# A change to a kernel

A Trainium2 kernel in Tile. Each change is traced through the code before it is run; then its result is given, and at the end why.

## The inputs

From the reference program:

~~~python
D_MODEL = 1024
BATCH = 1
SEQ = 256
DEPTH = 1
HEAD_DIM = 64
N_HEADS_MOBA = 8
N_HEADS_SB = 8
MOBA_WIDTH = N_HEADS_MOBA * HEAD_DIM
SB_WIDTH = N_HEADS_SB * HEAD_DIM
N_BRANCHES = 2
IN_WIDTH = 3 * MOBA_WIDTH + 3 * SB_WIDTH + N_BRANCHES * D_MODEL
MOBA_BLOCK = 256
MOBA_TOPK = 3
MOBA_Q_CHUNK = 16
SB_Q_BLOCK = 128
D_FF = 2816
CONV_WIDTH = 3
REL_BUCKETS = 32
REL_MAX_DIST = 128
NORM_EPS = 1e-6
NEG_INF = -1e30
kernel_name = 'hybrid_moba_stickbreaking_convffn_block'
_drawn_inputs = setup_inputs
def setup_inputs(seed: int = 0) -> dict:
    key = jax.random.key(seed)
    ks = jax.random.split(key, 16)
    f32 = jnp.float32
    nrm = lambda k, shp, sc: jax.random.normal(k, shp, f32) * sc
    return {
        'x': nrm(ks[0], (BATCH, SEQ, D_MODEL), 1.0),
        'c': nrm(ks[1], (BATCH, D_MODEL), 1.0),
        'w_ada': nrm(ks[2], (DEPTH, D_MODEL, 6 * D_MODEL), D_MODEL ** -0.5),
        'b_ada': nrm(ks[3], (DEPTH, 6 * D_MODEL), 0.02),
        'g_mix': 1.0 + nrm(ks[4], (DEPTH, D_MODEL), 0.05),
        'w_in': nrm(ks[5], (DEPTH, D_MODEL, IN_WIDTH), D_MODEL ** -0.5),
        'w_br_moba': nrm(ks[6], (DEPTH, MOBA_WIDTH, D_MODEL), MOBA_WIDTH ** -0.5),
        'w_br_sb': nrm(ks[7], (DEPTH, SB_WIDTH, D_MODEL), SB_WIDTH ** -0.5),
        'w_out': nrm(ks[8], (DEPTH, D_MODEL, D_MODEL), D_MODEL ** -0.5),
        'rel_bias': nrm(ks[9], (N_HEADS_MOBA, REL_BUCKETS), 0.5),
        'g_ffn': 1.0 + nrm(ks[10], (DEPTH, D_MODEL), 0.05),
        'w_up': nrm(ks[11], (DEPTH, D_MODEL, 2 * D_FF), D_MODEL ** -0.5),
        'w_conv': nrm(ks[12], (DEPTH, CONV_WIDTH, 2 * D_FF), CONV_WIDTH ** -0.5),
        'b_conv': nrm(ks[13], (DEPTH, 2 * D_FF), 0.02),
        'w_down': nrm(ks[14], (DEPTH, D_FF, D_MODEL), D_FF ** -0.5),
        'g_final': 1.0 + nrm(ks[15], (D_MODEL,), 0.05),
    }
def setup_inputs(seed=0):
    import zlib
    import numpy as np
    out = dict(_drawn_inputs(seed))
    spreads = {}
    factors = {'b_conv': 4.883}
    for name, (base, spread) in spreads.items():
        noise = np.random.default_rng([zlib.crc32(name.encode()), seed]).standard_normal(out[name].shape)
        drawn = base * np.exp(spread * noise) if base else spread * noise
        out[name] = __import__('jax').numpy.asarray(drawn.astype(out[name].dtype))
    for name, factor in factors.items():
        out[name] = (out[name] * factor).astype(out[name].dtype)
    return out
~~~

## The kernel

This version passes the check below. Parts that the changes do not touch are left out, as marked.

~~~python
import math
from contextlib import ExitStack
import concourse.bass as bass
import concourse.tile as tile
from concourse import mybir
from concourse.masks import make_identity
from concourse._compat import with_exitstack
F32 = mybir.dt.float32
F32R = mybir.dt.float32r
AF = mybir.ActivationFunctionType
ALU = mybir.AluOpType
AX = mybir.AxisListType
PSUM = bass.MemoryType.PSUM
DRAM = bass.MemoryType.DRAM
P = 128
D = 1024
KT = D // P
S = 256
NT = S // P
HD = 64
NH = 8
HW = NH * HD
NHP = NH // 2
DFF = 2816
NF = DFF // P
BUCKETS = 32
MAXD = 128
EPS = 1e-6
NEG = -1e30
def bucket_ranges():
    half = BUCKETS // 2
    def bucket(n):
        if n < half:
            return n
        v = half + int(math.log(n / half) / math.log(MAXD / half) * (BUCKETS - half) + 1e-9)
        return min(v, BUCKETS - 1)
    out = {}
    for n in range(S):
        b = bucket(n)
        lo, hi = out.get(b, (n, n))
        out[b] = (min(lo, n), max(hi, n))
    return out
@with_exitstack
def block_kernel(ctx: ExitStack, tc: tile.TileContext, x, c, w_ada, b_ada, g_mix, w_in, w_br_moba,
# ... lines 45 to 50 left out
    start = ExitStack()
    start.enter_context(tc.manual_schedule())
    const = ctx.enter_context(tc.tile_pool(name="const", bufs=1))
    rawp = ctx.enter_context(tc.tile_pool(name="rawp", bufs=3))
    whp = ctx.enter_context(tc.tile_pool(name="whp", bufs=6))
    wlp = ctx.enter_context(tc.tile_pool(name="wlp", bufs=6))
    adap = ctx.enter_context(tc.tile_pool(name="adap", bufs=2))
    small = ctx.enter_context(tc.tile_pool(name="small", bufs=2))
    mm = ctx.enter_context(tc.tile_pool(name="mm", bufs=3, space=PSUM))
    pp = ctx.enter_context(tc.tile_pool(name="pp", bufs=1, space=PSUM))
    sm = ctx.enter_context(tc.tile_pool(name="sm", bufs=4, space=PSUM))
    dram = ctx.enter_context(tc.tile_pool(name="dram", bufs=1, space=DRAM))
    att_scope, st_scope = ExitStack(), ExitStack()
    attb = att_scope.enter_context(tc.tile_pool(name="attb", bufs=1))
    toep = attb.tile([P, NH, S], F32, tag="gb", name="toep")
    st = st_scope.enter_context(tc.tile_pool(name="st", bufs=1))
    def bank(pool, name):
        return pool.tile([P, 512], F32, tag="bank", name=name)
    def slot(tag, shape, dtype, name):
        return const.tile(shape, dtype, tag=tag, name=name)
    cr = const.tile([KT, P], F32, name="cr")
    nc.sync.dma_start(cr, c.rearrange("o (r p) -> (o r) p", p=P))
    xs = []
    for t in range(NT):
        xt = slot(f"x{t}", [P, D], F32, f"x{t}")
        nc.scalar.dma_start(xt, x[t * P:(t + 1) * P, :])
        xs.append(xt)
    nc.scalar.preload_act_table_set("natural_log_exp_and_others")
    ones = const.tile([P, P], F32, name="ones")
    nc.vector.memset(ones, 1.0)
    neghalf = const.tile([P, 1], F32, name="neghalf")
    nc.vector.memset(neghalf, -0.5)
    ident = const.tile([P, P], F32, name="ident")
    nc.gpsimd.affine_select(ident, ones, pattern=[[1, P]], base=0, channel_multiplier=-1,
                            compare_op=ALU.is_equal, fill=0.0)
    ca = const.tile([P, KT], F32, name="ca")
    ce = const.tile([P, KT], F32, name="ce")
    cps = bank(sm, "cps")
    nc.tensor.transpose(cps[:, :KT], cr, ident[:KT, :KT])
    nc.scalar.activation(ce, cps[:, :KT], AF.Exp, scale=-1.0)
    nc.vector.tensor_scalar(ce, ce, 1.0, None, op0=ALU.add)
    nc.vector.reciprocal(ce, ce)
    nc.vector.tensor_mul(ca, ce, cps[:, :KT])
    cw = const.tile([P, KT, 32], F32, name="cw")
# ... lines 95 to 97 left out
    def warm_up(n):
        for _ in range(n):
            nc.tensor.matmul(warm[:, 0:P], ones, ident, start=True, stop=True)
    warm_up(12)
    def rstd_of(ss, name):
        ms = small.tile([P, 1], F32, tag="ms", name=f"ms_{name}")
        if ss.shape[1] == 2:
            nc.vector.tensor_add(ms, ss[:, 0:1], ss[:, 1:2])
            nc.vector.tensor_scalar(ms, ms, 1.0 / D, EPS, op0=ALU.mult, op1=ALU.add)
        else:
            nc.vector.tensor_scalar(ms, ss, 1.0 / D, EPS, op0=ALU.mult, op1=ALU.add)
        r = small.tile([P, 1], F32, tag="rstd", name=f"rstd_{name}")
        nc.gpsimd.tensor_tensor(r, ms, neghalf, op=ALU.pow)
        return r
    def raw_tile(name):
        return rawp.tile([P, 2048], F32, tag="raw", name=f"raw_{name}")
    def split_hi(t, a, name):
        wh = whp.tile([P, 1024], F32R, tag="wh", name=f"wh_{name}")
        nc.scalar.copy(wh, t[:, a:a + 1024])
        return wh
    def split_lo(t, a, name, wh, eng):
        wl = wlp.tile([P, 1024], F32R, tag="wl", name=f"wl_{name}")
        eng.tensor_sub(wl, t[:, a:a + 1024], wh.bitcast(F32))
        return wl
    def hilo(hi, lo, src_, scale=None):
        if scale is None:
            nc.scalar.copy(hi, src_)
            nc.vector.tensor_sub(lo, src_, hi.bitcast(F32))
        else:
            nc.scalar.activation(hi, src_, AF.Copy, scale=scale)
            nc.vector.scalar_tensor_tensor(lo, src_, scale, hi.bitcast(F32), op0=ALU.mult,
                                           op1=ALU.subtract)
    def hilo2(hi, lo, src_, scale=None):
        if scale is None:
            nc.scalar.copy(hi, src_)
        else:
            nc.scalar.activation(hi, src_, AF.Copy, scale=scale)
        yield 1
        if scale is None:
            nc.vector.tensor_sub(lo, src_, hi.bitcast(F32))
        else:
            nc.vector.scalar_tensor_tensor(lo, src_, scale, hi.bitcast(F32), op0=ALU.mult, op1=ALU.subtract)
    def tiles(*ts):
        def at(k):
            for t in ts:
                if k < t.shape[1]:
                    return t[:, k, :]
                k -= t.shape[1]
        return at
    def mm3(ps, xh, xl, k, t, wh, wl, c0, first, last):
        sl = slice(t * P, (t + 1) * P)
        n = ps.shape[-1]
        for i, (sx, w) in enumerate(((xh, wh), (xh, wl), (xl, wh))):
            nc.tensor.matmul(ps, sx(k)[:, sl], w[:, c0:c0 + n], start=first and i == 0, stop=last and i == 2)
    PAIRS, RAWS = 6, 3
    class Stage:
        def __init__(self, nm, kts, loader, xh, xl, finish, fm=False, half=False):
            self.half, self.cols = half, 256 if half else 512
            self.nm, self.kts, self.loader = nm, kts, loader
            self.xh, self.xl, self.finish = xh, xl, finish
            self.fm = fm
            self.ps = [None] * NT
    class Stream:
        def __init__(self):
            self.units, self.raws = [], []
            self.banks, self.four = 0, False
            self.loaded = self.split_ = self.high = 0
            self.look = lambda u: (u + 2, u + 2)
            self.left, self.w = {}, {}
            self.events = 0
            self.on_pool = ()
        def add(self, st):
            first = len(self.units)
            per, each = 2048 // st.cols, 1024 // st.cols
            for k0 in range(0, st.kts, per):
                n = min(per, st.kts - k0)
                self.raws.append((st, k0, n, len(self.units)))
                for kk in range(0, n, each):
                    self.left[len(self.units)] = NT
                    self.units.append((st, k0 + kk, len(self.raws) - 1, kk))
            return range(first, len(self.units))
        def add_two(self, sts):
            first = len(self.units)
            self.raws.append((sts[0], 0, 8, first))
            for i, st in enumerate(sts):
                self.left[len(self.units)] = NT
                self.units.append((st, 0, len(self.raws) - 1, 4 * i))
            return range(first, first + 2)
        def ahead(self, u):
            while self.loaded < len(self.raws) and self.loaded < RAWS + self.raw_done():
                st, k0, n, _ = self.raws[self.loaded]
                t = raw_tile(f"{st.nm}_{k0}")
                st.loader(t[:, :n * st.cols].rearrange("p (k f) -> p k f", f=st.cols), k0, n)
                self.w[("raw", self.loaded)] = t
                self.loaded += 1
            oldest = min((v for v, l in self.left.items() if l), default=len(self.units))
            last = min(len(self.units), oldest + PAIRS)
            high, low = self.look(u)
            if self.high < last and self.high <= high and self.units[self.high][2] < self.loaded:
                st, k0, ri, kk = self.units[self.high]
                self.w[self.high] = (split_hi(self.w[("raw", ri)], kk * st.cols, f"{st.nm}_{k0}"),)
                self.high += 1
                if high > low:
                    return True
            if self.split_ < self.high and self.split_ <= low:
                st, k0, ri, kk = self.units[self.split_]
                wh = self.w[self.split_][0]
                self.w[self.split_] = wh, split_lo(self.w[("raw", ri)], kk * st.cols, f"{st.nm}_{k0}", wh,
                                                   nc.gpsimd if self.split_ in self.on_pool else nc.vector)
                self.split_ += 1
                return True
            return False
        def raw_done(self):
            return self.units[self.split_][2] if self.split_ < len(self.units) else len(self.raws)
        def bank(self, name):
            self.banks += self.four
            return bank(pp if self.four and self.banks % 4 == 0 else mm, name)
        def mm(self, t, u):
            st, k0, _, _ = self.units[u]
            while self.ahead(u):
                pass
            w = self.w[u]
            if st.half:
                return self.mm_half(u, w)
            if t is None:
                return self.mm_fm(u, w)
            if k0 == 0:
                st.ps[t] = self.bank(f"ps_{st.nm}_{t}")
            for kk in range(2):
                mm3(st.ps[t], st.xh, st.xl, k0 + kk, t, w[0], w[1], kk * 512, k0 + kk == 0, k0 + kk == st.kts - 1)
            self.left[u] -= 1
            if k0 + 2 == st.kts:
                tasks.append([0, st.finish(t, st.ps[t])])
            self.events += 1
            tick()
        def mm_halves(self, us):
            for half in range(2):
                for u in us:
                    while self.ahead(u):
                        pass
                    st, k0, _, _ = self.units[u]
                    if k0 == 0:
                        st.ps[1] = (st.ps[1] or []) + [self.bank(f"ps_{st.nm}_1{half}")]
                    for kk in range(2):
                        mm3(st.ps[1][half][:, 0:256], st.xh, st.xl, k0 + kk, 1, *self.w[u], kk * 512 + half * 256,
                            k0 + kk == 0, k0 + kk == st.kts - 1)
                    if k0 + 2 == st.kts:
                        run(st.finish(1, [p_[:, 0:256] if i == half else None for i, p_ in enumerate(st.ps[1])]))
                    if half:
                        self.left[u] -= 1
                        self.events += 1
                        tick()
        def mm_fm(self, u, w):
            st, k0, _, _ = self.units[u]
            first, last = k0 == 0, k0 + 2 == st.kts
            prods = [(kk, sx, wi) for kk in range(2) for sx, wi in ((st.xh, w[0]), (st.xh, w[1]), (st.xl, w[0]))]
            if first:
                st.ps = [None, None]
            def product(n, f):
                kk, sx, wi = prods[n]
                nc.tensor.matmul(st.ps[f // 2][:, f % 2 * S:(f % 2 + 1) * S],
                                 wi[:, kk * 512 + f * P:kk * 512 + (f + 1) * P], sx(k0 + kk),
                                 start=first and n == 0 and f % 2 == 0, stop=last and n == 5 and f % 2 == 1)
            for half in range(2):
                if first:
                    st.ps[half] = self.bank(f"ps_{st.nm}_{half}")
                if first or last:
                    for n in range(6):
                        for f in (2 * half, 2 * half + 1):
# ... lines 267 to 271 left out
                self.left[u] -= 1
                if last:
                    tasks.append([0, st.finish(None, (half, st.ps[half]))])
                self.events += 1
                tick()
        def mm_half(self, u, w):
            st, k0, _, _ = self.units[u]
            first, last = k0 == 0, k0 + 4 == st.kts
            if first:
                st.ps = self.bank(f"ps_{st.nm}")
            for kk in range(4):
                for n, (sx, wi) in enumerate(((st.xh, w[0]), (st.xh, w[1]), (st.xl, w[0]))):
                    x_, cols = sx(k0 + kk), wi[:, kk * 256:(kk + 1) * 256]
                    for f in range(2):
                        a = slice(f * P, (f + 1) * P)
                        nc.tensor.matmul(st.ps[:, f * S:(f + 1) * S], cols[:, a] if st.fm else x_[:, a],
                                         x_ if st.fm else cols, start=first and kk == n == f == 0,
                                         stop=last and kk == 3 and n == 2 and f == 1)
                if kk % 2:
                    self.left[u] -= 1
                    if last and kk == 3:
                        tasks.append([0, st.finish(None, st.ps)])
                    self.events += 1
                    tick()
    by_hand = [True]
    def pin(ins):
        return ins if by_hand[0] else tc.keep_in_program_order(ins)
    tasks = []
    def tick():
        for task in list(tasks):
            task[0] -= 1
            if task[0] < 0:
                try:
                    task[0] = (next(task[1]) or 1) - 1
                except StopIteration:
                    tasks.remove(task)
    def drain():
        while tasks:
            tick()
    def spawn(gen, delay=0):
        tasks.append([delay, gen])
    stream = Stream()
    def together(us):
        for u in us:
            st_ = stream.units[u][0]
            for t in (None,) if st_.fm or st_.half else range(NT):
                stream.mm(t, u)
    def staggered(us, lag, ends=False):
        us = list(us)
        for i in range(len(us) + lag):
            if ends and i >= lag:
                if i < len(us):
                    stream.mm_halves(us[i - lag:i - lag + 1])
                elif i == len(us):
                    stream.mm_halves(us[i - lag:])
            elif i >= lag:
                stream.mm(1, us[i - lag])
            if i < len(us):
                stream.mm(0, us[i])
    def columns(wv, c0, w=512):
        def loader(dst, k0, n):
            nc.sync.dma_start(dst, wv[k0 * P:(k0 + n) * P, c0:c0 + w].rearrange("(k p) f -> p k f", p=P))
        return loader
    xT = st.tile([P, KT, S], F32, name="xT")
    def square(t):
        sq = slot(f"xn{t}", [P, D], F32, f"sq{t}")
        ss = small.tile([P, 1], F32, tag="ss1", name=f"ss1_{t}")
        nc.scalar.activation(sq, xs[t], AF.Square, accum_out=ss)
        return ss
    def turn(t, ss):
        r = rstd_of(ss, f"n1_{t}")
        for half in range(2):
            sl = slice(half * 512, (half + 1) * 512)
            nc.vector.tensor_scalar(xs[t][:, sl], xs[t][:, sl], r, None, op0=ALU.mult)
        tps = [bank(mm, f"xt{t}{half}") for half in range(2)]
        for j in range(KT):
            nc.tensor.transpose(tps[j // 4][:, j % 4 * P:(j % 4 + 1) * P], xs[t][:, j * P:(j + 1) * P], ident)
        return tps
    def put_xT(t, tps, copy):
        for half in range(2):
            copy(xT[:, 4 * half:4 * half + 4, t * P:(t + 1) * P], tps[half].rearrange("p (a b) -> p a b", a=4))
    hh = slot("hh", [P, KT, S], F32R, "hh")
    hl = slot("hl", [P, KT, S], F32R, "hl")
    rrow = slot("row2", [NH, 512], F32, "rrow")
    rdram = dram.tile([NH, 512], F32, name="rdram")
    trif = slot("trif", [P, P], F32, "trif")
    def bias_rows():
        nc.gpsimd.memset(rrow, NEG)
        for b, (n0, n1) in bucket_ranges().items():
            n = n1 - n0 + 1
            nc.gpsimd.tensor_copy(rrow[:, 255 - n1:256 - n0], rb[:, b:b + 1].to_broadcast([NH, n]))
        nc.gpsimd.dma_start(rdram, rrow)
        nc.gpsimd.affine_select(trif, ones, pattern=[[-1, P]], base=0, channel_multiplier=1,
                                compare_op=ALU.is_ge, fill=0.0)
    def bias_load():
        nc.sync.dma_start(toep, bass.AP(tensor=rdram.tensor, offset=rdram.offset,
                                          ap=[[1, P], [512, NH], [1, S]]))
    onesr = const.tile([P, P], F32R, name="onesr")
    tri = const.tile([P, P], F32R, name="tri")
    QA, KA, VA, QB, KB, VB, GA, GB = 0, 512, 1024, 1536, 2048, 2560, 3072, 4096
# ... lines 372 to 374 left out
    def ada_load(j):
        ads[j] = st.tile([P, 2, KT, P], F32, tag="ada", name=f"ada{j}", bufs=4)
        for i in range(2):
            c0 = i * D + j * P
            nc.sync.dma_start(ads[j][:, i, :, :], w_ada[:, c0:c0 + P].rearrange("(k p) f -> p k f", p=P))
    def win_load(j):
        wws[j] = raw_tile(f"wA{j}")
        nc.sync.dma_start(wws[j][:, :1536], w_in[j * P:(j + 1) * P, QA:QA + 1536])
    def row_sums(j):
        cs = bank(sm, f"cs_{j}")
        for k in range(KT):
            g = slice(k % 4 * 32, k % 4 * 32 + 32)
            nc.tensor.matmul(cs[g, 0:S].rearrange("p (i f) -> p i f", i=2), cw[:, k, :], ads[j][:, :, k, :],
                             start=k < 4, stop=k >= 4)
        row = small.tile([P, S], F32, tag="acc0", name=f"row_{j}")
        nc.vector.tensor_copy(row, cs[:, 0:S])
        return row
    def column_sums(j, row):
        ps = bank(sm, f"h1_{j}")
        for i in range(2):
            nc.tensor.matmul(ps[:, i:i + 1], row[:, i * P:(i + 1) * P], ones[:, 0:1], start=i == 0, stop=i == 1)
        return ps
    def products(j, wp):
        def qk(n, f):
            nc.tensor.matmul(psqk[f // 2][:, f % 2 * S:(f % 2 + 1) * S], wp[0][n == 2][:, f * P:(f + 1) * P],
                             (hh, hl, hh)[n][:, j, :], start=j == 0 and n == 0 and f % 2 == 0,
                             stop=j == KT - 1 and n == 2 and f % 2 == 1)
        def v(n, t):
            nc.tensor.matmul(psv[t], (hh, hl, hh)[n][:, j, t * P:(t + 1) * P], wp[1][n == 2][:, 0:512],
                             start=j == 0 and n == 0, stop=j == KT - 1 and n == 2)
        if j == KT - 1:
            for b in (0, 2, 1, 3):
# ... lines 407 to 422 left out
    def run(gen, n=None):
        while n is None or n > 0:
            if next(gen, gen) is gen:
                return
            n = None if n is None else n - 1
    def modulated(j, ps):
        ab = small.tile([P, 2], F32, tag="ab", name=f"ab_{j}")
        nc.scalar.activation(ab[:, 0:1], ps[:, 1:2], AF.Identity, bias=bg[:, j:j + 1], scale=gmix[:, j:j + 1])
        nc.scalar.activation(ab[:, 1:2], ps[:, 0:1], AF.Identity, bias=vc[:, j:j + 1])
        nc.scalar.activation(hh[:, j, :], xT[:, j, :], AF.Identity, bias=ab[:, 1:2], scale=ab[:, 0:1])
        return ab
    def h_lo(j, ab):
        hf = small.tile([P, 512], F32, tag="hf", name=f"hf_{j}", bufs=3)[:, :S]
        nc.vector.tensor_scalar(hf, xT[:, j, :], ab[:, 0:1], ab[:, 1:2], op0=ALU.mult, op1=ALU.add)
        nc.vector.tensor_sub(hl[:, j, :], hf, hh[:, j, :].bitcast(F32))
# ... lines 438 to 441 left out
    rb = const.tile([NH, BUCKETS], F32, name="rb")
# ... lines 443 to 453 left out
    vc = const.tile([P, 108], F32, name="vc")
    nc.scalar.copy(vc, vps[:, :108])
    b1 = const.tile([P, 48], F32, name="b1")
    nc.vector.tensor_scalar(b1, vc[:, 0:48], 1.0, None, op0=ALU.add)
    gmix, gffn, bconv = vc[:, 48:56], vc[:, 56:64], vc[:, 64:108]
    bg = const.tile([P, KT], F32, name="bg")
# ... lines 460 to 464 left out
    def w_parts(j):
        wh = [whp.tile([P, 1024], F32R, tag="wh", name=f"wh{x_}{j}") for x_ in "AB"]
        wl = [wlp.tile([P, 1024], F32R, tag="wl", name=f"wl{x_}{j}") for x_ in "AB"]
        def hi(i, a, n):
            nc.scalar.copy(wh[i][:, a:a + n], wws[j][:, i * 1024 + a:i * 1024 + a + n])
        def lo(i, a, n):
            nc.vector.tensor_sub(wl[i][:, a:a + n], wws[j][:, i * 1024 + a:i * 1024 + a + n],
                                 wh[i][:, a:a + n].bitcast(F32))
        return list(zip(wh, wl)), hi, lo
# ... lines 474 to 510 left out
    att = att_scope.enter_context(tc.tile_pool(name="att", bufs=1, reuse_waits="tile"))
    aw = att_scope.enter_context(tc.tile_pool(name="aw", bufs=1, reuse_waits="tile"))
    def tokens(tp, n, back):
        tp = tp[:, 0:n * P].rearrange("p (a b) -> p a b", a=n)
        return tp[:, :, ::-1] if back else tp
    class QK:
        def __init__(self):
            self.q, self.k = {}, {}
        def place(self, tile_, at, what, pairs, ps, back=False):
            for i, hp in enumerate(pairs):
                getattr(self, what)[hp] = tile_[:, at + i, :], tile_[:, KT // 2 + at + i, :]
            n = len(pairs)
            yield from hilo2(*(tile_[:, m:m + n, :].rearrange("p a (b c) -> p (a b) c", c=P)
                               for m in (at, KT // 2 + at)), tokens(ps, 2 * n, back), 0.125 if what == "q" else None)
    def v_operand(nm):
        vh = att.tile([P, NT, HW], F32R, tag="vh", name=f"{nm}h")
        vl = att.tile([P, NT, HW], F32R, tag="vl", name=f"{nm}l")
        def put(t, ps):
            yield from hilo2(vh[:, t, :], vl[:, t, :], ps)
        return vh, vl, put
    def pv(ph, pl, vh, vl, hp, oh, ol, nm):
# ... lines 532 to 537 left out
        for i, (v, p_) in enumerate(seq):
            nc.tensor.matmul(o[:, :, P:S], v[:, 1, cols], p_[:, :, S:S + P], start=False, stop=i == 2)
        yield 1
        halves = [(slice(h * HD, (h + 1) * HD), po[h * HD:(h + 1) * HD, h * S:(h + 1) * S]) for h in range(2)]
# ... lines 542 to 546 left out
    def pair_scores(kind, hp, qk, blocks, nm):
        (qh, ql), (kh, kl) = qk.q[hp], qk.k[hp]
        ps = [bank(sm, f"{nm}_{2 * hp + e}") for e in range(2)]
        for q, k, cs in blocks:
            for i, (q_, k_) in enumerate(((qh, kh), (qh, kl), (ql, kh))):
                for e in range(2):
                    rows = slice(e * HD, (e + 1) * HD)
                    a, b = (q_[rows, q], k_[rows, k]) if kind == "q" else (k_[rows, k], q_[rows, q])
                    nc.tensor.matmul(ps[e][:, cs], a, b, start=i == 0, stop=i == 2)
        return ps
    W = S + P
    parts = (slice(0, S), slice(S, W))
    def pair_tile(tag, nm, dtype=F32):
        return aw.tile([P, 2, W], dtype, tag=tag, name=nm, bufs=2 if tag in ("zs", "ph") else 1)
    def moba_pair(hp, qk, v, oh, ol):
# ... lines 562 to 564 left out
        mx = small.tile([P, 4], F32, tag="mx", name=f"mx_{hp}")
        su = small.tile([P, 4], F32, tag="su", name=f"su_{hp}")
        each = [(e, i, cs, slice(2 * e + i, 2 * e + i + 1)) for e in range(2) for i, cs in enumerate(parts)]
        for e, i, cs, m in each:
            nc.vector.tensor_tensor_reduce(sb[:, e, cs], ps[e][:, cs], toep[:, 2 * hp + e, i * P:S], 1.0, NEG, ALU.add,
                                           ALU.max, mx[:, m])
        nc.vector.tensor_scalar(mx, mx, -1.0, None, op0=ALU.mult)
# ... lines 572 to 582 left out
        for e in range(2):
            tp = bank(sm, f"pt_{hp}{e}")
            for i, c0 in enumerate((S, 0, P)):
                nc.tensor.transpose(tp[:, i * P:(i + 1) * P], sb[:, e, c0:c0 + P], ident)
            tps.append([x_[:, e, :].rearrange("p (a b) -> p a b", a=3) for x_ in (ph, pl)] + [tokens(tp, 3, True)])
        yield 1
        for hi, lo, back in tps:
# ... lines 590 to 595 left out
    def past(t):
        d = t.rearrange("p e (a b) -> p e a b", b=P)
        for e in range(2):
            x_ = d[:, e, 0:3:2, :]
            nc.gpsimd.affine_select(x_, x_, pattern=[[0, 2], [1, P]], base=0, channel_multiplier=-1,
                                    compare_op=ALU.is_gt, fill=NEG)
    def stick_pair(hp, qk, v, oh, ol):
# ... lines 603 to 614 left out
        nc.scalar.activation(t, t, AF.Ln, bias=1.0)
        logs.append(hp)
        yield 2
        nc.vector.scalar_tensor_tensor(t, zs, 0.0, t, op0=ALU.max, op1=ALU.add)
        yield 1
        kh_, kl_ = pair_tile("kh", f"lkh_{hp}", F32R), pair_tile("kl", f"lkl_{hp}", F32R)
# ... lines 621 to 625 left out
        for e in range(2):
            for i, r in enumerate((kl_, kh_)):
                nc.tensor.matmul(cu[e], tri, r[:, e, :], start=i == 0, stop=False)
                nc.tensor.matmul(cu[e][:, P:S], onesr, r[:, e, S:W], start=False, stop=i == 1)
        yield 1
        for e in range(2):
            nc.vector.tensor_sub(zs[:, e, :], zs[:, e, :], cu[e])
        yield 1
        nc.scalar.activation(zs, zs, AF.Exp)
        ph, pl = pair_tile("ph", f"ah_{hp}", F32R), pair_tile("pl", f"al_{hp}", F32R)
        nc.scalar.copy(ph, zs)
        yield 2
        nc.vector.tensor_sub(pl, zs, ph.bitcast(F32))
        yield 2
        yield from pv(ph, pl, v[0], v[1], hp, oh, ol, f"s{hp}")
    def heads(kind, qk, v, oh, ol, starts):
        for hp in range(NHP):
            while stream.events < starts[hp]:
                yield 1
            spawn(kind(hp, qk, v, oh, ol))
    def acc_tile(nm):
        if nm == "gtf":
            return ffn.tile([P, D], F32, name="acc_gtf")
        return slot("h2l", [P, 2 * D], F32, "acc_scf")[:, 0:D] if nm == "scf" else slot("row2", [P, D], F32, f"acc_{nm}")
    def ada_part(base, nm, starts, bias=False):
        acc = acc_tile(nm)
        if bias:
            nc.gpsimd.memset(acc, 0.0)
            nc.gpsimd.dma_start(acc[0:1, :], b_ada[:, base:base + D])
        w = []
        def mac(k):
            if k == 0 and not bias:
                nc.vector.tensor_scalar(acc, w[k], ca[:, 0:1], None, op0=ALU.mult)
            else:
                nc.vector.scalar_tensor_tensor(acc, w[k], ca[:, k:k + 1], acc, op0=ALU.mult, op1=ALU.add)
        for k in range(KT):
            while stream.events < starts[k]:
                yield 1
            w.append(adap.tile([P, D], F32, tag="ada", name=f"ada_{nm}{k}"))
            pin(nc.sync.dma_start(w[k], w_ada[k * P:(k + 1) * P, base:base + D]))
            if k:
                mac(k - 1)
        yield 3
        mac(KT - 1)
        return acc
    def bcast_part(base, nm, g, starts):
        acc = yield from ada_part(base, nm, starts, True)
        parts = [adap.tile([P, D], F32R, tag="ada", name=f"bc_{nm}{i}") for i in range(2)]
        hilo(parts[0], parts[1], acc)
        yield 1
        for i in range(2):
            ps = bank(sm, f"bc_{nm}{i}")
            for n, part in enumerate(parts):
                nc.tensor.matmul(ps, onesr, part[:, i * 512:(i + 1) * 512], start=n == 0, stop=n == 1)
            yield 1
            nc.scalar.copy(g[:, i * 512:(i + 1) * 512], ps)
    gt_m = slot("row1", [P, D], F32, "gt_m")
    ab2 = const.tile([P, 2, KT], F32, name="ab2")
    def modulation(starts):
# ... lines 685 to 707 left out
        for m in range(n + 2):
            while stream.events < (starts[m] if m < n else starts[n - 1] + 3 * (m - n + 1)):
                yield 1
            if m > 1:
                i, k = divmod(m - 2, KT)
                if k == 0 and i:
                    acc[i] = acc_tile(parts_[i][0])
                    nc.vector.tensor_scalar(acc[i], w[m - 2], ca[:, 0:1], None, op0=ALU.mult)
                else:
                    nc.vector.scalar_tensor_tensor(acc[i], w[m - 2], ca[:, k:k + 1], acc[i], op0=ALU.mult, op1=ALU.add)
                if k == KT - 1:
                    spawn(finish(i), 2)
            if m < n:
                i, k = divmod(m, KT)
                w[m] = adap.tile([P, D], F32, tag="ada", name=f"ada_{parts_[i][0]}{k}")
                nc.sync.dma_start(w[m], w_ada[k * P:(k + 1) * P, parts_[i][1] * D:(parts_[i][1] + 1) * D])
    gates = {}
    def gate_put(g, q):
        def put(t, ps):
            if g not in gates:
                gates[g] = att.tile([P, KT, S], F32, tag=("ga", "gc")[g], name=f"gate{g}")
            gt = gates[g][:, 2 * q:2 * q + 2, :].rearrange("p a b -> p (a b)")
            if g == 0:
                nc.scalar.activation(gt, ps, AF.Tanh, scale=0.5)
            else:
                nc.scalar.copy(gt, ps)
                while len(logs) < NHP:
                    yield 1
                pin(nc.scalar.activation(gt, gt, AF.Tanh, scale=0.5))
            yield 1
# ... lines 738 to 740 left out
    va, vb = v_operand("va"), None
    ta = [slot(s_, [P, KT, S], F32R, f"{x_}a") for x_, s_ in (("q", "h2h"), ("k", "h2l"))]
    qk_puts = [[qka.place(ta[0], 2 * i, "q", (2 * i, 2 * i + 1), psqk[i], True),
                qka.place(ta[1], 2 * i, "k", (2 * i, 2 * i + 1), psqk[2 + i])] for i in range(2)]
# ... lines 745 to 747 left out
    for t in range(NT):
        spawn(va[2](t, psv[t]), 2)
    oah, oal = (slot(f"x{i}", [P, NHP, S], F32R, f"oa{i}") for i in range(2))
    obh, obl = (slot(f"xn{i}", [P, NHP, S], F32R, f"ob{i}") for i in range(2))
    tb = {}
    def pairs_put(p0, what):
        def put(t, ps):
            if p0 not in tb:
                tb[p0] = (attb.tile([P, KT, S], F32R, tag="gb", name="qk01") if p0 == 0
                          else slot("h2h", [P, KT, S], F32R, "qk23"))
            yield from qkb.place(tb[p0], 0 if what == "q" else 2, what, (p0, p0 + 1), ps)
        return put
    vbs = []
    def vb_put(i):
        def put(t, ps):
            if not vbs:
                vbs.extend(v_operand("vb"))
            vh, vl = (x_[:, :, i * 256:(i + 1) * 256] for x_ in vbs[:2])
            yield from hilo2(vh, vl, ps.rearrange("p (a b) -> p a b", a=NT))
        return put
    def front(nm, c0, put, fm=True):
        return [stream.add(Stage(nm, KT, columns(w_in, c0, 256), tiles(hh), tiles(hl), put, fm=fm, half=True))]
    units = []
    for q in range(4):
        units += front(f"ga{q}", GA + q * 256, gate_put(0, q))
    for p0 in (0, 2):
        for what, c0 in (("q", QB), ("k", KB)):
            units += front(f"{what}b{p0}", c0 + p0 * P, pairs_put(p0, what))
    for i in range(2):
        units += front(f"vb{i}", VB + i * 256, vb_put(i), False)
    for q in range(4):
        units += front(f"gb{q}", GB + q * 256, gate_put(1, q))
    zh = slot("hh", [P, KT, S], F32R, "zh")
    zl = slot("hl", [P, KT, S], F32R, "zl")
    def gated(g, q, ps):
        gt = gates[g][:, 2 * q:2 * q + 2, :]
        nc.vector.scalar_tensor_tensor(gt, gt, 1.0, ps.rearrange("p (a b) -> p a b", a=2), op0=ALU.add, op1=ALU.mult)
        return gt
    def ya_put(q):
        def put(t, ps):
            gated(0, q, ps)
            yield 1
        return put
    def yb_put(q):
        def put(t, ps):
            g1, g0 = gated(1, q, ps), gates[0][:, 2 * q:2 * q + 2, :]
            nc.vector.tensor_add(g0, g0, g1)
            yield from hilo2(zh[:, 2 * q:2 * q + 2, :], zl[:, 2 * q:2 * q + 2, :], g0, 0.5)
        return put
    xr, xn = [None] * NT, [None] * NT
    ss2 = [small.tile([P, 2], F32, tag="ss2", name=f"ss2_{t}") for t in range(NT)]
    h2 = []
    def residual(t, ps, sl, row, ss, e):
        nc.vector.tensor_mul(e, ps, row[:, sl])
        nc.vector.tensor_add(xr[t][:, sl], xr[t][:, sl], e)
        nc.scalar.activation(e, xr[t][:, sl], AF.Square, accum_out=ss)
    def out_put(i):
        def put(t, ps):
            with tc.high_priority(offset=0):
                if i == 0:
                    xn[t] = slot(f"xn{t}", [P, D], F32, f"xn{t}")
                sl = slice(i * 512, (i + 1) * 512)
                residual(t, ps, sl, gt_m, ss2[t][:, i:i + 1], xn[t][:, sl])
            if i == 0:
                return
            if not h2:
                h2.extend(slot(n, [P, KT, S], F32R, f"{n}_") for n in ("h2h", "h2l"))
            with tc.high_priority(offset=200):
                r = rstd_of(ss2[t], f"n2_{t}")
                for half in range(2):
                    sl = slice(half * 512, (half + 1) * 512)
                    nc.vector.tensor_scalar(xn[t][:, sl], xr[t][:, sl], r, None, op0=ALU.mult)
            yield 2
            tsl = slice(t * P, (t + 1) * P)
            tp = []
            for half in range(2):
                tp.append(bank(sm, f"h2t{t}{half}"))
                for a in range(4):
                    j = half * 4 + a
                    with tc.high_priority(offset=400):
                        nc.tensor.transpose(tp[half][:, a * P:(a + 1) * P], xn[t][:, j * P:(j + 1) * P], ident)
            for half in range(2):
                with tc.high_priority(offset=0):
                    hf = small.tile([P, 4, P], F32, tag="hf", name=f"h2f{t}{half}", bufs=3)
                    for a in range(4):
                        j = half * 4 + a
                        s_ = tp[half][:, a * P:(a + 1) * P]
                        if a % 2:
                            nc.vector.tensor_scalar(hf[:, a, :], s_, ab2[:, 0, j:j + 1], ab2[:, 1, j:j + 1],
                                                    op0=ALU.mult, op1=ALU.add)
                        else:
                            nc.scalar.activation(hf[:, a, :], s_, AF.Identity, bias=ab2[:, 1, j:j + 1],
                                                 scale=ab2[:, 0, j:j + 1])
                    s4 = slice(half * 4, half * 4 + 4)
                    hilo(h2[0][:, s4, tsl], h2[1][:, s4, tsl], hf)
        return put
    def h2_at(i):
        return lambda k: h2[i][:, k, :]
    def two_columns(wv, c0):
        loads = [columns(wv, c0 + i * 256, 256) for i in range(2)]
        def loader(dst, k0, n):
            for i in range(2):
                loads[i](dst[:, 4 * i:4 * i + 4, :], 0, 4)
        return loader
    y_units = [stream.add_two([Stage(f"{nm}{q + i}", NHP, two_columns(wb, q * 256), tiles(o[0]), tiles(o[1]), put(q + i),
                                     fm=True, half=True) for i in range(2)])
               for nm, wb, o, put in (("ya", w_br_moba, (oah, oal), ya_put), ("yb", w_br_sb, (obh, obl), yb_put))
               for q in (0, 2)]
    out_units = [stream.add(Stage(f"out{i}", KT, columns(w_out, i * 512), tiles(zh), tiles(zl), out_put(i)))
                 for i in range(2)]
    def up_loader(g):
        def loader(dst, k0, n):
            for part in range(2):
                c0 = part * DFF + g * 256
                nc.sync.dma_start(dst[:, :, part * 256:(part + 1) * 256],
                                  w_up[k0 * P:(k0 + n) * P, c0:c0 + 256].rearrange("(k p) f -> p k f", p=P))
        return loader
    def up_put(g):
        ue, cv = [None] * NT, [None] * 2
        def put(t, ps):
            if t is not None:
                ue[t] = ffn.tile([P, 512], F32, tag="ue", name=f"ue{g}_{t}", bufs=2)
                nc.scalar.copy(ue[t], ps)
                if t == 0:
                    return
                yield 1
            for part in range(2) if t is not None else ps[:1]:
                cv[part] = ct = ffn.tile([P, 2, S], F32, tag="cv", name=f"cv{g}{part}", bufs=4)
                if t is None:
                    tp = ps[1]
                else:
                    tp = bank(sm, f"ut{g}{part}")
                    for b in range(2):
                        for tt in range(NT):
                            nc.tensor.transpose(tp[:, b * S + tt * P:b * S + (tt + 1) * P],
                                                ue[tt][:, part * 256 + b * P:part * 256 + (b + 1) * P], ident)
                for b in range(2):
                    fb = part * NF + 2 * g + b
                    nc.scalar.activation(ct[:, b, :], tp[:, b * S:(b + 1) * S], AF.Identity,
                                         bias=bconv[:, fb:fb + 1], scale=wc[:, 88 + fb:89 + fb])
                yield 1 if t is None else 6
                for b in range(2):
                    fb = part * NF + 2 * g + b
                    for d in (1, 2):
                        nc.vector.scalar_tensor_tensor(ct[:, b, d:], tp[:, b * S:(b + 1) * S - d],
                                                       wc[:, (2 - d) * 44 + fb:(2 - d) * 44 + fb + 1], ct[:, b, d:],
                                                       op0=ALU.mult, op1=ALU.add)
                if part == 0:
                    if t is None:
                        return
                    yield 1
            nc.scalar.activation(cv[1], cv[1], AF.Gelu_apprx_tanh)
            yield 1
            nc.vector.tensor_mul(cv[0], cv[0], cv[1])
            i, k = (0, 2 * g) if 2 * g < KT else (1, 2 * g - KT)
            nc.scalar.copy(ah[i][:, k:k + 2, :], cv[0])
            yield 1
            nc.vector.tensor_sub(al[i][:, k:k + 2, :], cv[0], ah[i][:, k:k + 2, :].bitcast(F32))
        return put
    def stacked(ts):
        def at(k):
            return ts[0][:, k, :] if k < KT else ts[1][:, k - KT, :]
        return at
    ah, al, ss3 = [], [], []
    up_units = [stream.add(Stage(f"up{g}", KT, up_loader(g), h2_at(0), h2_at(1), up_put(g), fm=g > 0))
                for g in range(NF // 2)]
    def down_put(i):
        def part(t, ps, a, w):
            col = a // 256 - (a > 0)
            e = small.tile([P, 512], F32, tag="hf", name=f"fy{t}{a}", bufs=3)[:, :w]
            sl = slice(a, a + w)
            residual(t, ps, sl, gt_f, ss3[t][:, col:col + 1], e)
            if a == 0:
                yo[t] = slot(f"xn{t}", [P, D], F32, f"yo{t}")
            if col < 2:
                nc.vector.tensor_mul(yo[t][:, sl], xr[t][:, sl], gfin[:, sl])
                ms = small.tile([P, 1], F32, tag=f"ms3{col}", name=f"ms3_{t}{col}")
            else:
                ms = small.tile([P, 1], F32, tag="ms", name=f"ms3_{t}{col}")
            nc.vector.tensor_scalar(ms, ss3[t][:, col:col + 1], 1.0 / D, pre[t] if col else EPS, op0=ALU.mult, op1=ALU.add)
            pre[t] = ms
            if col < 2:
                return
            rs = small.tile([P, 1], F32, tag="rstd", name=f"rstd_n3_{t}")
            nc.gpsimd.tensor_tensor(rs, ms, neghalf, op=ALU.pow)
            nc.vector.tensor_mul(yo[t][:, sl], xr[t][:, sl], gfin[:, sl])
            nc.scalar.mul(yo[t][:, 0:CUT], yo[t][:, 0:CUT], rs)
            nc.sync.dma_start(out[t * P:(t + 1) * P, 0:CUT], yo[t][:, 0:CUT])
            nc.vector.tensor_scalar(yo[t][:, CUT:], yo[t][:, CUT:], rs, None, op0=ALU.mult)
            nc.scalar.dma_start(out[t * P:(t + 1) * P, CUT:], yo[t][:, CUT:])
        def put(t, ps):
            if i == 0:
                part(t, ps, 0, 512)
            else:
                for b, p_ in enumerate(ps if t else (ps[:, 0:256], ps[:, 256:512])):
                    if p_ is not None:
                        part(t, p_, 512 + b * 256, 256)
            yield 1
        return put
    CUT = 448
    pre = [None] * NT
    yo = [None] * NT
    down_units = [stream.add(Stage(f"down{i}", NF, columns(w_down, i * 512), stacked(ah), stacked(al), down_put(i)))
                  for i in range(2)]
    stream.on_pool = up_units[0][0:2]
    stream.look = lambda u: (min(u + 3, 2 * u + 1), min(u + 2, 2 * u))
    while stream.ahead(0):
        pass
    for put in stream_ready:
        run(put)
    spawn(modulation([3 + int(2.6 * i) for i in range(3 * KT)]))
    spawn(heads(moba_pair, qka, va, oah, oal, [2 + 5 * hp for hp in range(NHP)]))
    spawn(heads(stick_pair, qkb, vbs, obh, obl, [26, 32, 38, 44]))
    for us in units:
        together(us)
    for us in y_units:
        together(us)
    for t in range(NT):
        xr[t] = slot(f"x{t}", [P, D], F32, f"xr{t}")
        nc.sync.dma_start(xr[t], x[t * P:(t + 1) * P, :])
    start.close()
    by_hand[0] = False
    stream.look = lambda u: (u + 2, u + 2)
    stream.four = True
    staggered([u for us in out_units for u in us], 4)
    att_scope.close()
    ffn = ctx.enter_context(tc.tile_pool(name="ffn", bufs=1))
    wcr = [slot("trif", [88, P], F32, "wcr0"), slot("vr", [44, P], F32, "wcr1")]
    wcf = w_conv.rearrange("k (r p) -> (k r) p", p=P)
    nc.gpsimd.dma_start(wcr[0], wcf[0:88])
    nc.gpsimd.dma_start(wcr[1], wcf[88:132])
    for l_, n in ((ah, "hh"), (al, "hl")):
        l_.append(slot(n, [P, KT, S], F32R, f"{n}_a0"))
        l_.append(ffn.tile([P, NF - KT, S], F32R, name=f"{n}_a1"))
    staggered(up_units[0], 4)
    wps = bank(sm, "wps")
    nc.tensor.transpose(wps[:, 0:88], wcr[0], ident[:88, :88])
    nc.tensor.transpose(wps[:, 88:132], wcr[1], ident[:44, :44])
    wc = const.tile([P, 132], F32, name="wc")
    nc.vector.tensor_copy(wc, wps[:, 0:132])
    gt_f = slot("row2", [P, D], F32, "gt_f")
    e0 = stream.events
    spawn(bcast_part(5 * D, "gtf", gt_f, [e0 + 6 * i for i in range(KT)]))
    for us in up_units[1:]:
        together(us)
    gfin = slot("row1", [P, D], F32, "gfin")
    nc.gpsimd.dma_start(gfin, bass.AP(tensor=g_final.tensor, offset=g_final.offset, ap=[[0, P], [1, D]]))
    ss3.extend(small.tile([P, 3], F32, tag="ss3", name=f"ss3_{t}") for t in range(NT))
    together(down_units[0])
    staggered(down_units[1], 4, ends=True)
    drain()
_INS = ['x', 'c', 'w_ada', 'b_ada', 'g_mix', 'w_in', 'w_br_moba', 'w_br_sb', 'w_out', 'rel_bias', 'g_ffn',
        'w_up', 'w_conv', 'b_conv', 'w_down', 'g_final']
_OUTS = [((1, 256, 1024), 'float32')]
def kernel(**inputs):
    import numpy as _np
    import concourse.bacc as _bacc
    import concourse.tile as _tile
    from concourse import mybir as _mybir
    from concourse.bass_utils import run_bass_kernel_spmd as _run
    nc = _bacc.Bacc("TRN2", target_bir_lowering=False, num_devices=1)
    arrays, args = {}, []
    for name in _INS:
        a = _np.ascontiguousarray(inputs[name])
        arrays[f"in_{name}_dram"] = a
        args.append(nc.dram_tensor(f"in_{name}_dram", a.shape, _mybir.dt.from_np(a.dtype), kind="ExternalInput").ap())
    for i, (shape, dtype) in enumerate(_OUTS):
        dt = _mybir.dt.from_np(_np.dtype(dtype))
        args.append(nc.dram_tensor(f"out_{i}_dram", shape, dt, kind="ExternalOutput").ap())
    with _tile.TileContext(nc) as tc:
        block_kernel(tc, *args)
    r = _run(nc, [arrays], core_ids=[0])
    got = tuple(r.results[0][f"out_{i}_dram"] for i in range(len(_OUTS)))
    return got[0]
~~~

## The check

Each version is built for the chip and then run in the instruction-level simulator with its race detector on. The run must end, and the outputs must be finite and agree with the reference within bounds. A version can fail by a data race, a semaphore race, a deadlock, NaN or inf, wrong values, a read of memory that it has not written, or a refusal by the build. The simulator fills memory that was never written with NaN and refuses most reads of bytes that still belong to an earlier tile. Tile gives a tile its slot at its first write; tiles of one tag take their slots in the order in which the code first writes them, while other ready work may be reordered; a deadlock over slots is found when the kernel is built.

## Change 1, to the kernel above

~~~diff
--- before.py
+++ after.py
@@ -112,11 +112,11 @@
     def raw_tile(name):
         return rawp.tile([P, 2048], F32, tag="raw", name=f"raw_{name}")
     def split_hi(t, a, name):
-        wh = whp.tile([P, 1024], F32R, tag="wh", name=f"wh_{name}")
+        wh = pair_of(whp, "wh", f"wh_{name}")
         nc.scalar.copy(wh, t[:, a:a + 1024])
         return wh
     def split_lo(t, a, name, wh, eng):
-        wl = wlp.tile([P, 1024], F32R, tag="wl", name=f"wl_{name}")
+        wl = pair_of(wlp, "wl", f"wl_{name}")
         eng.tensor_sub(wl, t[:, a:a + 1024], wh.bitcast(F32))
         return wl
     def hilo(hi, lo, src_, scale=None):
@@ -149,7 +149,12 @@
         n = ps.shape[-1]
         for i, (sx, w) in enumerate(((xh, wh), (xh, wl), (xl, wh))):
             nc.tensor.matmul(ps, sx(k)[:, sl], w[:, c0:c0 + n], start=first and i == 0, stop=last and i == 2)
-    PAIRS, RAWS = 6, 3
+    RAWS = 3
+    extra = []
+    def pair_of(own, tag, name):
+        taken[tag] = (taken[tag] + 1) % 8 if extra else 0
+        return (extra[0] if taken[tag] > 6 or extra and not taken[tag] else own).tile([P, 1024], F32R, tag=tag, name=name)
+    taken = {"wh": 0, "wl": 0}
     class Stage:
         def __init__(self, nm, kts, loader, xh, xl, finish, fm=False, half=False):
             self.half, self.cols = half, 256 if half else 512
@@ -191,7 +196,7 @@
                 self.w[("raw", self.loaded)] = t
                 self.loaded += 1
             oldest = min((v for v, l in self.left.items() if l), default=len(self.units))
-            last = min(len(self.units), oldest + PAIRS)
+            last = min(len(self.units), oldest + (8 if extra else 6))
             high, low = self.look(u)
             if self.high < last and self.high <= high and self.units[self.high][2] < self.loaded:
                 st, k0, ri, kk = self.units[self.high]
@@ -316,9 +321,11 @@
             st_ = stream.units[u][0]
             for t in (None,) if st_.fm or st_.half else range(NT):
                 stream.mm(t, u)
-    def staggered(us, lag, ends=False):
+    def staggered(us, lag, ends=False, hook=None):
         us = list(us)
         for i in range(len(us) + lag):
+            if hook and i == hook[0]:
+                hook[1]()
             if ends and i >= lag:
                 if i < len(us):
                     stream.mm_halves(us[i - lag:i - lag + 1])
@@ -645,7 +652,7 @@
             spawn(kind(hp, qk, v, oh, ol))
     def acc_tile(nm):
         if nm == "gtf":
-            return ffn.tile([P, D], F32, name="acc_gtf")
+            return slot("row1", [P, D], F32, "acc_gtf")
         return slot("h2l", [P, 2 * D], F32, "acc_scf")[:, 0:D] if nm == "scf" else slot("row2", [P, D], F32, f"acc_{nm}")
     def ada_part(base, nm, starts, bias=False):
         acc = acc_tile(nm)
@@ -866,7 +873,7 @@
         ue, cv = [None] * NT, [None] * 2
         def put(t, ps):
             if t is not None:
-                ue[t] = ffn.tile([P, 512], F32, tag="ue", name=f"ue{g}_{t}", bufs=2)
+                ue[t] = small.tile([P, 512], F32, tag="hf", name=f"ue{g}_{t}", bufs=3)
                 nc.scalar.copy(ue[t], ps)
                 if t == 0:
                     return
@@ -909,7 +916,7 @@
             return ts[0][:, k, :] if k < KT else ts[1][:, k - KT, :]
         return at
     ah, al, ss3 = [], [], []
-    up_units = [stream.add(Stage(f"up{g}", KT, up_loader(g), h2_at(0), h2_at(1), up_put(g), fm=g > 0))
+    up_units = [stream.add(Stage(f"up{g}", KT, up_loader(g), h2_at(0), h2_at(1), up_put(g), fm=g > 1))
                 for g in range(NF // 2)]
     def down_put(i):
         def part(t, ps, a, w):
@@ -949,7 +956,6 @@
     yo = [None] * NT
     down_units = [stream.add(Stage(f"down{i}", NF, columns(w_down, i * 512), stacked(ah), stacked(al), down_put(i)))
                   for i in range(2)]
-    stream.on_pool = up_units[0][0:2]
     stream.look = lambda u: (min(u + 3, 2 * u + 1), min(u + 2, 2 * u))
     while stream.ahead(0):
         pass
@@ -969,26 +975,30 @@
     by_hand[0] = False
     stream.look = lambda u: (u + 2, u + 2)
     stream.four = True
-    staggered([u for us in out_units for u in us], 4)
-    att_scope.close()
-    ffn = ctx.enter_context(tc.tile_pool(name="ffn", bufs=1))
     wcr = [slot("trif", [88, P], F32, "wcr0"), slot("vr", [44, P], F32, "wcr1")]
     wcf = w_conv.rearrange("k (r p) -> (k r) p", p=P)
     nc.gpsimd.dma_start(wcr[0], wcf[0:88])
     nc.gpsimd.dma_start(wcr[1], wcf[88:132])
-    for l_, n in ((ah, "hh"), (al, "hl")):
-        l_.append(slot(n, [P, KT, S], F32R, f"{n}_a0"))
-        l_.append(ffn.tile([P, NF - KT, S], F32R, name=f"{n}_a1"))
-    staggered(up_units[0], 4)
     wps = bank(sm, "wps")
     nc.tensor.transpose(wps[:, 0:88], wcr[0], ident[:88, :88])
     nc.tensor.transpose(wps[:, 88:132], wcr[1], ident[:44, :44])
     wc = const.tile([P, 132], F32, name="wc")
     nc.vector.tensor_copy(wc, wps[:, 0:132])
+    ffn = None
+    def after_attention():
+        nonlocal ffn
+        att_scope.close()
+        ffn = ctx.enter_context(tc.tile_pool(name="ffn", bufs=1))
+        extra.append(ctx.enter_context(tc.tile_pool(name="wx", bufs=2)))
+        for l_, n in ((ah, "hh"), (al, "hl")):
+            l_.append(slot(n, [P, KT, S], F32R, f"{n}_a0"))
+            l_.append(ffn.tile([P, NF - KT, S], F32R, name=f"{n}_a1"))
+    staggered([u for us in out_units for u in us], 6, hook=(4, after_attention))
+    staggered([u for us in up_units[0:2] for u in us], 6)
     gt_f = slot("row2", [P, D], F32, "gt_f")
     e0 = stream.events
     spawn(bcast_part(5 * D, "gtf", gt_f, [e0 + 6 * i for i in range(KT)]))
-    for us in up_units[1:]:
+    for us in up_units[2:]:
         together(us)
     gfin = slot("row1", [P, D], F32, "gfin")
     nc.gpsimd.dma_start(gfin, bass.AP(tensor=g_final.tensor, offset=g_final.offset, ap=[[0, P], [1, D]]))
~~~

### Trace

1. The diff in order.
- `split_hi`/`split_lo`: tiles now come from `pair_of`, tags "wh"/"wl", 4096 B each, own pool (6) or `extra[0]` (2).
- `PAIRS` becomes `8 if extra else 6`; `taken` counts per tag.
- `staggered` gains `hook`.
- `acc_gtf` moves from `ffn` to const tag "row1".
- `ue` moves to `small` tag "hf", bufs=3.
- `fm=g > 1`: up1 becomes token-major.
- `on_pool` assignment removed.
- `wcr`, `wps`, `wc` move ahead of the out units.
- `after_attention` closes `att_scope` and opens `ffn` and `wx` at i=4. Lags become 6, `up_units[0:2]` are staggered, and the loop starts at 2.

2. `pair_of`. Without `extra`, `taken` stays 0 and `extra and not taken` is falsy, so the tile is from own. With it, counts run 1..6 own, 7 and 0 extra. The names are bound before the first `ahead` call. `w_parts` uses `whp` directly, early. The cycle length is 8.

3. Transition of the pairs. Call the first out unit u0; the out stages hold 4 units each, 8 in all. At i=3, oldest=u0, last=u0+6, look=u0+5, so six own pairs are live. At i=4 the hook runs; `ahead(u0+4)` splits u0+6 with taken=1, from own, which is full. Does this deadlock? The copy needs u0 released, which needs `mm(1,u0)` at i=6. That one needs u0's pair, zh/zl and bank out0_1, nothing of u0+6. Banks go out0_0, out1_0, out0_1 in `mm`, out1_1 in `pp`, so none waits for evacuation. In program order `mm(1, us[i - lag])` precedes `mm(0, us[i])`, so u0+6 is first used after u0 is finished. Likewise u0+7 needs u0+1, and u0+8, u0+9 (split at i=7) need u0+2, u0+3, whose t=1 matmuls need no later pair. A stall, not a cycle.

4. Later pairs. u0+6..u0+11 are own 1..6, u0+12 and u0+13 extra, u0+14 and u0+15 own again. The second stagger holds u0+8..u0+15 live: own 3,4,5,6, extra, extra, own 1,2, eight distinct slots. u0+16 takes the slot of u0+8, allowed once `mm(1,u0+8)` has run at i=6, where last=u0+17. From there the period equals the window. The down stagger (lag 4, look +2) needs fewer than eight.

5. Early close of attention memory. Who touches `att`, `attb`, `aw` after i=4? `yb_put` for q=3 starts on the last y event and yields after the hi write; its lo, reading `gates[0]`, runs on the tick of i=0. The probabilities and v feed ob, whose writes must precede yb's matmuls. Parts of `stick_pair` and `moba_pair` are left out, but their products are consumed by then. `finish` in `modulation` is left out; the printed `acc_tile` and `adap` tiles are const or adap. Nothing printed reaches attention tiles after the hook.

6. Space. Old ffn: 28672 (a1 tiles) + 8192 (cv) + 4096 (ue) + 4096 (acc) = 45056 B. New: 36864 + 16384 (`wx`) = 53248 B. Freed scope, printed tags: toep 8192, vh+vl 8192, ga+gc 16384, and `aw` at 3072 B each: zs×2, ph×2, pl, kh, kl = 21504. Sum 54272 B. The new pools fit within what the attention pools held; hidden tags only raise that figure.

7. a0 tiles. `slot(n, ...)` on tags hh/hl is called at i=4 while zh/zl are read until i=13. A slot is taken at first write; that is in `up_put(0)`, after the first stagger. The kernel does the same with `zh` over `hh`.

8. h2 timing. `out_put(1)(0)` is spawned at i=7, writes h2 two ticks later, before up0's `mm(0)`. `out_put(1)(1)` is spawned at i=13 and writes h2 on the second tick of the second stagger; `mm(1)` of up0 comes at i=6. Both writes precede the reads.

9. row1. gt_m is last read in `out_put(1)(1)` on the last out tick; `acc_gtf` is first written after the second stagger. It is consumed near e0+50, and 9 stages × 8 = 72 events pass before gfin takes the slot. gt_f is written before down.

10. hf rotation. Write order: h2f00, h2f01, h2f10, h2f11, ue0_0 (event 4), ue1_0 (event 10), ue0_1 (event 12), ue1_1 (event 16). With three slots ue1_1 needs ue0_0 released. Its last reads are the part-1 transposes of g=0: event 13 part 0, `yield 6` to event 19, then event 20. So the copy stands earlier in the code than the release. Is it a cycle? In `sm` the order is ut0_0, ut1_0 (event 17), ut0_1 (event 20), and ut1_0 reads ue1_1.

11. ut1_0's first write is the transpose with tt=0, which reads only ue1_0, already present. So ut1_0 takes its slot without ue1_1; its tt=1 transpose waits. ut0_1 then has a free bank among four, and its inputs ue0_0, ue0_1 exist. By then `start.close()` has ended manual scheduling, so ready transposes may go ahead of the waiting one. ue0_0 is released, ue1_1 written, ut1_0 completed. The cv order blocks cv01 behind cv10, but ut0_1's transposes do not need cv01. The cycle is open, though only by reordering on TensorE.

12. cv, 4 slots: cv00, cv10, cv01, cv20, cv11, cv21. cv11 waits for the `tensor_mul` of g=0 (event 27), cv01's last read; g=0's remaining steps need no later cv. That closes. The next `mm` banks up2_0, up2_1 and up3_0 follow the ue0_0, ue1_0 and ue0_1 copies; up3_1 in `pp` follows the ue1_1 copy.

13. wcr move. Tags trif and vr are printed here only as early constants (vr's lines are left out). `wc` is written before any `up_put`; the transposes are SBUF to PSUM and the copy is PSUM to SBUF on VectorE, legal since the Trainium skill gives VectorE PSUM reads. up1 token-major uses the same loader layout, [k, 512], and `mm3` takes columns kk*512 with n=512, one bank. Lo on VectorE instead of GpSimd reads SBUF only.

14. Weighing. No certain fault appears. The riskiest access is the ue1_1 copy into a three-slot tag before ue0_0's last reads; the line closing it is the transpose over `ue[tt]` with tt=0 first, which gives ut1_0 its bank without ue1_1, outside manual scheduling. If that reordering were unavailable, a deadlock at build would come first. The forecast is that the version should pass.

Verdict before the run: it passes the check (chance of passing: 69 in 100).

### Result

The version passed the check.

## Why change 1 passed

A near version read memory that it had not written, or went out of bounds:

~~~text
RuntimeError: Attempt to read data for sbuf tensor h2h__2639 (id: 327) accessed memory that's potentially conflicting with
  - qk23_1501 (line 70, id: 200)
~~~

From that version to this one:

~~~diff
--- before.py
+++ after.py
@@ -994,5 +994,6 @@
             l_.append(slot(n, [P, KT, S], F32R, f"{n}_a0"))
             l_.append(ffn.tile([P, NF - KT, S], F32R, name=f"{n}_a1"))
-    staggered([u for us in out_units + up_units[0:2] for u in us], 6, hook=(4, after_attention))
+    staggered([u for us in out_units for u in us], 6, hook=(4, after_attention))
+    staggered([u for us in up_units[0:2] for u in us], 6)
     gt_f = slot("row2", [P, D], F32, "gt_f")
     e0 = stream.events
~~~

The easiest break is up0 reading `h2` before `out_put(1)` writes it. `put` ends its first part with `yield 2`, so the h2 writes are emitted two ticks after the queueing call's own tick, which runs that first part. In `mm` the matmuls are issued before `tick()`.

The near version ran one stagger over `out_units + up_units[0:2]`. There `mm(0, us[7])` queues the task at i=7; `mm(1, us[2])` at i=8 gives one tick; then `mm(0, us[8])` emits up0's first matmuls, and only its own tick reaches the h2 writes. Those matmuls read tag "h2h" while it still holds `qk23`. That fits the message, a read of `h2h_` conflicting with `qk23`; the message does not name the reading instruction.

With two calls, i=8 to i=13 of the out stagger add six ticks, so t=0 is written at the second. The t=1 task, queued at i=13, writes on the second tick of `staggered([u for us in up_units[0:2] for u in us], 6)`, before up0's `mm(1)` at i=6.

The rule comes from the code's emission order plus the checker: Tile orders a read only after writes already emitted.

On a chip. No chip run of this version is shown, and a pass in the simulator leaves that open.

The trace in hindsight. The forecast was right. Step 8 decided it, with correct ticks, though step 14 ranked the `hf` rotation as the main risk. Step 3 is false in "u0+8, u0+9 (split at i=7)": at i=6, `mm(1,u0)` has finished u0, so `ahead(u0+6)` has last=u0+9 and look u0+8, and u0+8 is split there; only u0+9 is split at i=7. Its conclusion stands, since u0+2 is released at i=8. Its "none waits for evacuation" holds only among the out banks, since the three `mm` slots held yb banks before and those are evacuated first. The pass settles the doubts of steps 10 and 11: the build found no slot cycle for ue1_1. It also settles the space of step 6 and the wcr tags of step 13, which, with step 5, rested partly on left-out lines. Step 12 leaned on the partly omitted `mm_fm`.

To carry over. When software-pipelined stages are merged into or split across one staggered loop, count the ticks from a delayed producer task's queueing to its writes, and check that the consumer's first matmul is emitted after them.
